# A change to a kernel

A Trainium2 kernel in raw Bass. Each change is traced through the code before it is run; then its result is given, and at the end why.

## The inputs

From the reference program:

~~~python
D_MODEL = 1024
BATCH = 1
SEQ = 2048
DEPTH = 1
DEC_BATCH = 8
DEC_SEQ = 1
PAST_LEN = 4096
PAGE_SIZE = 128
GLA_HEADS = 4
GLA_DV = D_MODEL // 2 // GLA_HEADS
GLA_DK = GLA_DV // 2
GLA_WIDTH = GLA_HEADS * GLA_DV
GLA_KWIDTH = GLA_HEADS * GLA_DK
GLA_RANK = 16
GLA_TAU = 16.0
GLA_CHUNK = 64
SWA_HEADS = 8
SWA_HD = 64
SWA_KV_HEADS = 2
SWA_GROUP = SWA_HEADS // SWA_KV_HEADS
SWA_WIDTH = SWA_HEADS * SWA_HD
SWA_KVWIDTH = SWA_KV_HEADS * SWA_HD
WINDOW = 128
MIX_WIDTH = GLA_WIDTH + SWA_WIDTH
EPS = 1e-6
NEG_INF = -1e30
SPLITS = (GLA_KWIDTH, GLA_KWIDTH, GLA_WIDTH, GLA_WIDTH, GLA_RANK,
          SWA_WIDTH, SWA_KVWIDTH, SWA_KVWIDTH, SWA_WIDTH)
IN_WIDTH = sum(SPLITS)
SPLIT_POINTS = [int(o) for o in np.cumsum(SPLITS)[:-1]]
kernel_name = "hymba_gla_swa_sink_step"
_drawn_inputs = setup_inputs
def setup_inputs(seed: int = 0) -> dict:
    key = jax.random.key(seed)
    ks = jax.random.split(key, 16)
    w_buf = min(WINDOW, PAST_LEN)
    f32 = jnp.float32
    return {
        "x_prompt": jax.random.normal(ks[0], (BATCH, SEQ, D_MODEL), f32),
        "x_sample": jax.random.normal(ks[1], (DEC_BATCH, DEC_SEQ, D_MODEL), f32),
        "state_gla": 0.5 * jax.random.normal(ks[2], (DEPTH, DEC_BATCH, GLA_HEADS, GLA_DK, GLA_DV), f32),
        "cache_win_k": jax.random.normal(ks[3], (DEPTH, DEC_BATCH, w_buf, SWA_KV_HEADS, SWA_HD), f32),
        "cache_win_v": jax.random.normal(ks[4], (DEPTH, DEC_BATCH, w_buf, SWA_KV_HEADS, SWA_HD), f32),
        "norm_in": 1.0 + 0.01 * jax.random.normal(ks[5], (DEPTH, D_MODEL), f32),
        "w_in": jax.random.normal(ks[6], (DEPTH, D_MODEL, IN_WIDTH), f32) * D_MODEL ** -0.5,
        "w_gate_up": jax.random.normal(ks[7], (DEPTH, GLA_RANK, GLA_KWIDTH), f32) * GLA_RANK ** -0.5,
        "b_gate": 0.1 * jax.random.normal(ks[8], (DEPTH, GLA_KWIDTH), f32),
        "gla_norm": 1.0 + 0.01 * jax.random.normal(ks[9], (DEPTH, GLA_DV), f32),
        "attn_sinks": 0.5 * jax.random.normal(ks[10], (DEPTH, SWA_HEADS), f32),
        "w_out": jax.random.normal(ks[11], (DEPTH, MIX_WIDTH, D_MODEL), f32) * MIX_WIDTH ** -0.5,
        "norm_f": 1.0 + 0.01 * jax.random.normal(ks[12], (D_MODEL,), f32),
    }
def setup_inputs(seed=0):
    import zlib
    import numpy as np
    out = dict(_drawn_inputs(seed))
    spreads = {}
    factors = {'norm_in': 3.645, 'gla_norm': 40.334, 'attn_sinks': 64.0, 'norm_f': 33.31}
    for name, (base, spread) in spreads.items():
        noise = np.random.default_rng([zlib.crc32(name.encode()), seed]).standard_normal(out[name].shape)
        drawn = base * np.exp(spread * noise) if base else spread * noise
        out[name] = __import__('jax').numpy.asarray(drawn.astype(out[name].dtype))
    for name, factor in factors.items():
        out[name] = (out[name] * factor).astype(out[name].dtype)
    return out
~~~

## The kernel

This version passes the check below. Parts that the changes do not touch are left out, as marked.

~~~python
from contextlib import ExitStack
import concourse.bass as bass
from concourse import mybir
F32 = mybir.dt.float32
F16 = mybir.dt.float16
BF16 = mybir.dt.bfloat16
I32 = mybir.dt.int32
ALU = mybir.AluOpType
ACT = mybir.ActivationFunctionType
AX = mybir.AxisListType
P = 128
D = 1024
DT = D // P
# ... lines 14 to 19 left out
FT = HG * DK // P
# ... lines 21 to 29 left out
OUT_GROUPS = 2
# ... lines 31 to 39 left out
STAGE_OF = [0, 1, 2, 3, 0, 2, 1, 0]
# ... lines 41 to 44 left out
    def __init__(self, off, j=None):
        self.off, self.j = off, j
# ... lines 47 to 61 left out
class Events:
    def __init__(self, sem, names):
        self.sem, self.names = sem, names
    def at(self, name, t):
        return t.n * len(self.names) + (self.names.index(name) + 1)
    def wait(self, eng, name, t):
        if not (t.static and t.off < 0):
            eng.wait_ge(self.sem, self.at(name, t))
class Ring:
# ... lines 71 to 84 left out
    def wait_full(self, eng, name, t):
        if self._in_head(t):
            eng.wait_ge(self.full, self.head.index((name, t.off)) + 1)
        else:
            eng.wait_ge(self.full, t.n * len(self.order) + (self._index(name, t) + 1))
    def wait_freed(self, eng, name, t):
        who = dict(self._list(t))[name]
        if self._in_head(t):
            before = self.head[:self.head.index((name, t.off)) + 1]
            eng.wait_ge(self.freed[who], sum(1 for u, _ in before if dict(self.order)[u] == who))
# ... lines 95 to 97 left out
        eng.wait_ge(self.freed[who], t.n * total + rank)
    def wait_free(self, eng, name, t):
        if self._in_head(t):
            i = self.head.index((name, t.off))
            if i >= 2:
                before, n = self.head[i - 2]
                self.wait_freed(eng, before, Tile(n))
            return
        i = self._index(name, t)
        if i >= 2:
            self.wait_freed(eng, self._list(t)[i - 2][0], t)
        else:
            self.wait_freed(eng, self.order[len(self.order) + i - 2][0], t + -1)
# ... lines 111 to 115 left out
def hymba_step_kernel(nc, xT_d, xq_d, xsT_d, xs_d, w_d, gin_d, gout_d, wgu_d, bg_d, sink_d, normf_d, normfT_d,
                      state_d, kcT_d, vc_d, sinks_s_d, ident_d, tri_d, lvl_d, leafscan_d, band_d, older_d, window_d,
                      y_d, ys_d, Sp_d, kp_d, vp_d, Ss_d, ksT_d, vs_d):
    with ExitStack() as ctx:
        def sb(name, shape, dt=F32):
            return ctx.enter_context(nc.sbuf_tensor(name, shape, dt))
        def sem(name):
            return ctx.enter_context(nc.semaphore(name))
        w_region = sb("w_in_hi_lo", [P, DT * IN_W])
        w_half = w_region[:, :].bitcast(F16).rearrange("p (s d c) -> p s d c", s=2, d=DT)
        w_hi, w_lo = w_half[:, 0], w_half[:, 1]
        wo_hi = sb("w_out_hi", [P, DT, D], F16)
        wo_lo = sb("w_out_lo", [P, DT, D], F16)
        xT = sb("xT", [P, DT, P])
        u_hi = sb("u_hi", [P, 2, DT, P], F16)
        u_lo = sb("u_lo", [P, 2, DT, P], F16)
        xq = sb("x_rows", [P, D])
        gq = sb("gla_q", [P, 2, FT, P])
        gk = sb("gla_k", [P, 2, FT, P])
        gv = sb("gla_v", [P, 2, HG * DV])
        sq = sb("win_q", [P, 2, GRP, P])
        kwin = sb("win_k", [P, 2, 2 * P])
        vwin = sb("win_v", [P, 2, 2, P])
        glow = sb("g_low", [P, 2, RANK])
        S_bd = sb("gla_state", [P, FT, 2, DV])
        normf = sb("norm_f", [P, D])
        normfT = sb("norm_f_T", [P, DT])
        flex = sb("flex", [P, 8192])
        stage = [flex[:, 4096 * s:4096 * s + 4096] for s in range(2)]
        stage += [w[:, :, :].rearrange("p d c -> p (d c)").bitcast(F32) for w in (wo_hi, wo_lo)]
        at = [0]
        def part(n):
            at[0] += n
            return flex[:, at[0] - n:at[0]]
        xres = part(D)
        QE = part(4 * FT * P).rearrange("p (l f h c) -> p l f h c", l=4, f=FT, h=2)
        gates = part(D)
        PT = part(2 * 2 * 2 * P).rearrange("p (s h k c) -> p s h k c", s=2, h=2, k=2)
        KST = part(HG * DK)
        at[0] = 4096
        EX = part(8 * FT * P).rearrange("p (s f c) -> p s f c", s=8, f=FT)
        PR = part(2 * 2 * P).rearrange("p (s h c) -> p s h c", s=2, h=2)
        QL = part(FT * P).rearrange("p (f c) -> p f c", f=FT)
        AT = part(HG * P).rearrange("p (h c) -> p h c", h=HG)
        bsum = part(FT * P).rearrange("p (f c) -> p f c", f=FT)
        assert at[0] <= 8192
        lsum = sb("decay_sum_leaf", [P, FT, P])
        ogT_hi = sb("ogT_hi", [P, DT, P], F16)
        ogT_lo = sb("ogT_lo", [P, DT, P], F16)
        junk = sb("junk", [P, D], BF16)
        glT = sb("g_lowT", [RANK, P])
        ident = sb("ident", [P, P])
        band = sb("band_bf16", [P, 2, P], BF16)
        older = sb("older_key", [P, P])
        window = sb("window_mask", [P, 2, P])
        leafmask = sb("leaf_mask", [P, P])
        lvlmask = sb("level_mask", [P, 4, DK])
        leafscan = sb("leaf_scan", [P, 2, P])
        diag = sb("rstd_diag", [P, P])
        gin = sb("norm_in", [P, DT])
        gout = sb("gla_norm", [P, DT])
        wgu = sb("w_gate_up", [RANK, HG * DK])
        bg = sb("b_gate", [P, FT])
        sink = sb("sinks", [P, 8])
        nsink = sb("neg_sinks", [P, 8])
        wabs = sb("w_abs", [P, 2, DT])
        wcol = sb("w_col", [P, 4])
        gs = sb("w_scale", [P, 2, DT])
        inv = sb("inv_scale", [P, NG])
        invq = sb("inv_scale_q", [P, 2])
        ones = sb("ones", [P, 1])
        xst = sb("x_stat", [P, 2, 8])
        ost = sb("o_stat", [P, 8, HG])
        hst = sb("h_stat", [P, 8])
        wst = sb("win_stat", [P, 6, 8])
        amax = sb("row_max", [P, 4])
        isc = sb("row_unscale", [P, 2])
        dec = sb("chunk_decay", [P, FT])
        banks = [ctx.enter_context(nc.psum_tensor(f"bank{i}", [P, 512], F32)) for i in range(8)]
        accS, accG = banks[6], banks[7]
        const_in = sem("const_in")
        w_in_sem = [sem(f"w_staged_{i}") for i in range(4)]
        xT_in = sem("xT_in")
        xq_in = sem("xq_in")
        xres_in = sem("xres_in")
        y_out = sem("y_out")
        tail_out = sem("tail_out")
        w_row = sem("w_rowmax_done")
        w_max = sem("w_max_done")
        w_scaled = sem("w_scale_done")
        w_dve = sem("w_dve_steps")
        w_hi_done = sem("w_hi_done")
        w_lo_done = sem("w_lo_done")
        w_lo_pool = sem("w_lo_pool")
        w_in_place = sem("w_scaled_in_place")
        w_hi_pool = sem("w_hi_for_pool")
        first_in = sem("first_in")
        ones_set = sem("ones_set")
        init = sem("init_done")
        pj = Ring(banks[0:2], sem("proj_full"), {"act": sem("proj_freed_act"), "dve": sem("proj_freed_dve")},
                  [("bc", "dve"), ("gqk", "act"), ("sq", "act"), ("sklow", "dve"), ("gv", "dve"),
                   ("gg", "act"), ("sg", "act")],
                  [("bc", "dve"), ("gqk", "act"), ("sq", "act"), ("sklow", "dve"), ("gv", "dve"), ("low", "act"),
                   ("gates", "act"), ("z", "dve"), ("kt", "dve"), ("kv0", "dve"), ("kv1", "dve"), ("sc0", "dve"),
                   ("sc1", "dve"), ("kv2", "dve"), ("kv3", "dve"), ("pT", "dve"), ("pv", "dve"), ("o", "dve"),
                   ("ss", "dve"), ("y", "dve"), ("hs", "dve")],
                  [("bc", 0), ("gqk", 0), ("bc", 1), ("sq", 0), ("sklow", 0), ("gqk", 1), ("sq", 1), ("gv", 0),
                   ("sklow", 1), ("gv", 1), ("gg", 0), ("sg", 0), ("gg", 1), ("sg", 1)])
        at_ring = Ring(banks[2:4], sem("attn_full"), {"act": sem("attn_freed_act"), "dve": sem("attn_freed_dve")},
                       [("s0", "dve"), ("s1", "dve"), ("s2", "dve"), ("s3", "dve"),
                        ("leaf0", "dve"), ("leaf1", "dve"), ("L1", "dve"), ("L2", "dve"),
                        ("y0", "dve"), ("y1", "dve")])
        tr = Ring(banks[4:6], sem("turn_full"), {"act": sem("turn_freed_act"), "dve": sem("turn_freed_dve")},
                  [("glT", "act"), ("z", "dve"), ("pt0", "dve"), ("pt1", "dve"), ("pt2", "dve"), ("pt3", "dve"),
                   ("KST", "act"), ("SU", "dve"), ("og0", "dve"), ("og1", "dve")])
        act_u = Events(sem("act_norm"), ["ssq", "ln", "exp", "hi"])
        dve_u = Events(sem("dve_norm"), ["ms", "n0", "n1", "rstd", "diag", "lo"])
        act_g = Events(sem("act_gla"), ["az", "ez", "l1", "leaf", "E"])
        dve_g = Events(sem("dve_gla"), ["mz", "la", "lc", "scan", "D", "leaf", "Q", "QF", "L16"])
        pool_g = Events(sem("pool_gla"), ["leaf", "D"])
        pool_w = Events(sem("pool_win"), ["gs"])
        win_kept = Events(sem("window_kept"), ["win"])
        dve_w = Events(sem("dve_win"), ["m0", "m1", "m2", "m3", "esi", "den", "rden"])
        act_w = Events(sem("act_win"), ["p0", "p1", "p2", "p3", "es"])
        pe_pv = Events(sem("pe_pv"), ["pv0", "pv1", "pv2", "pv3"])
        pe_o = Events(sem("pe_gla_out"), ["o"])
        dve_o = Events(sem("dve_out"), ["sg", "amw", "oms", "on0", "on1", "orstd", "gg", "am", "amc", "rsc", "gsc0",
                                        "gsc1", "isc", "hms", "hn0", "hn1", "hr", "y"])
        act_o = Events(sem("act_out"), ["oss", "oln", "oexp", "hi0", "hi1", "hss", "hln", "hexp"])
        kT_in = sem("sample_keys_in")
        v_in = sem("sample_values_in")
        state_in = sem("sample_state_in")
        sx_in = sem("sample_x_in")
        smp = {"act": Events(sem("sample_act"), ["az", "ez", "l1", "a", "exp", "oln", "oexp", "hln", "hexp"]),
               "dve": Events(sem("sample_dve"), [
                   "mz", "km", "qz", "q2", "la", "kT", "qsz", "qs", "mx0", "mx", "nm", "esi", "sum", "den", "rden",
                   "pn", "sq", "n0", "n1", "rstd", "on", "gg", "am", "amc", "rsc", "rscs", "og", "hi", "lo",
                   "isc", "h0", "h1", "hsq", "hsum", "hn0", "hn1", "hr", "hn", "out"]),
               "pool": Events(sem("sample_pool"), ["am"])}
        w_at = [0]
        def wpart(n):
            w_at[0] += n
            return w_region[:, w_at[0] - n:w_at[0]]
        s_state = wpart(NS * FT * DV).rearrange("p (b f c) -> p b f c", b=NS, f=FT)
        s_kT = wpart(NS * P).rearrange("p (b c) -> p b c", b=NS)
        s_v = wpart(NS * P).rearrange("p (b c) -> p b c", b=NS)
        s_km = wpart(NS * HG * DK).rearrange("p (b c) -> p b c", b=NS)[0:NS]
        s_kt = wpart(HG * DK)[0:NS]
        s_q2 = wpart(HG * NS).rearrange("p (f b h) -> p f b h", f=FT, b=NS)
        s_z = wpart(6 * FT * NS).rearrange("p (s f b) -> p s f b", s=6, f=FT)
        s_qs = wpart(NS * 8).rearrange("p (b h) -> p b h", b=NS)
        s_p = wpart(NS * P).rearrange("p (b c) -> p b c", b=NS)[0:8]
        s_st = wpart(8 * NS).rearrange("p (s b) -> p s b", s=8)[0:8]
        s_pT = wpart(NS * 8).rearrange("p (b h) -> p b h", b=NS)
        s_gates = wpart(DT * NS).rearrange("p (d b) -> p d b", d=DT)
        s_og = wpart(DT * NS).rearrange("p (d b) -> p d b", d=DT)
        s_ogh = wpart(DT * NS // 2).bitcast(F16).rearrange("p (d b) -> p d b", d=DT)
        s_ogl = wpart(DT * NS // 2).bitcast(F16).rearrange("p (d b) -> p d b", d=DT)
        s_x = wpart(DT * NS).rearrange("p (d b) -> p d b", d=DT)
        s_y = wpart(DT * NS).rearrange("p (d b) -> p d b", d=DT)
        s_h2 = wpart(DT * NS).rearrange("p (d b) -> p d b", d=DT)
        s_on = wpart(7 * NS * HG).rearrange("p (s c) -> p s c", s=7)
        s_am = wpart(6 * NS).rearrange("p (s b) -> p s b", s=6)
        s_hn = wpart(6 * NS).rearrange("p (s b) -> p s b", s=6)
        s_sink = sb("sample_sinks", [8, 2])
        s_knew = sb("sample_k_new", [P, NS])
        s_vnew_t = sb("sample_v_new", [NS, P])
        s_vnew = s_vnew_t[:, :]
        def after(eng, step):
            who, name = step.split("_")
            smp[who].wait(eng, name, Tile(0))
        def head(u, i):
            return (u // 2 * 2 + i) * KVH + u % 2
        def w_slice(g, w_in, w_out):
            if g < len(GROUPS):
                return w_in[:, :, COL[GROUPS[g][0]]:COL[GROUPS[g][0]] + GROUPS[g][1]]
            c = (g - len(GROUPS)) * D // OUT_GROUPS
            return w_out[:, :, c:c + D // OUT_GROUPS]
        def group_width(g):
# ... lines 295 to 302 stand in the diff
            o = EX[:, l].rearrange("p f (b c) -> p (f b) c", c=2 * s)
            mid = b[:, :, s - 1:s].broadcast_to([P, FT * P // (2 * s), s])
            E.tensor_tensor(o[:, :, 0:s], mid, b[:, :, 0:s], ALU.subtract)
            return E.tensor_tensor(o[:, :, s:2 * s], b[:, :, s:2 * s], mid, ALU.subtract)
        block = ctx.enter_context(nc.Block())
        def iterations(eng, body):
            body(Tile(0))
            with eng.Fori(0, (NT - 4) // 2) as j:
                body(Tile(1, j))
                body(Tile(2, j))
            for n in range(NT - 3, NT - 1):
                body(Tile(n))
        @block.sync
        def _(sp):
            def load_x(t):
                n = t.tokens
                if not (t.static and t.off < 1):
                    dve_u.wait(sp, "lo", t + -1)
                if t.sample:
                    sp.dma_start(xT[:, :, 0:n], xsT_d).then_inc(xT_in, 16)
                else:
                    sp.dma_start(xT[:, :, :], xT_d[bass.ds(t.n, 1)].rearrange("a p d c -> (a p) d c")
                                 ).then_inc(xT_in, 16)
                if not (t.static and t.off < 1):
                    act_u.wait(sp, "ssq", t + -1)
                src = xs_d if t.sample else xq_d[bass.ds(t.n, 1)].rearrange("a p c -> (a p) c")
                sp.dma_start(xq[0:n, :], src).then_inc(xq_in, 16)
            def load_w(g):
                n = group_width(g)
                off = DT * (COL[GROUPS[g][0]] if g < len(GROUPS) else IN_W + (g - len(GROUPS)) * D // OUT_GROUPS)
                before = [b for b in range(g) if STAGE_OF[b] == STAGE_OF[g]]
# ... lines 334 to 341 stand in the diff
            load_x(Tile(1))
            for g in LOAD_ORDER[2:4]:
                load_w(g)
            for dst, src in ((gout[:, :], gout_d), (wgu[:, :], wgu_d), (bg[:, :], bg_d), (sink[:, :], sink_d), (normf[:, :], normf_d),
                             (leafmask[:, :], tri_d), (lvlmask[:, :, :], lvl_d), (leafscan[:, :, :], leafscan_d),
                             (band[:, :, :], band_d), (older[:, :], older_d),
                             (window[:, :, :], window_d), (s_sink[:, 0:1], sinks_s_d),
                             (normfT[:, :], normfT_d)):
                sp.dma_start(dst, src).then_inc(const_in, 16)
            for g in LOAD_ORDER[4:]:
                load_w(g)
            sp.wait_ge(w_lo_done, NG)
            sp.wait_ge(w_lo_pool, NG)
            sp.wait_ge(w_hi_done, NG)
            def body(t):
                n = t.tokens
                if not (t.static and t.off == 0):
                    sp.wait_ge(y_out, t.n * 16)
                sp.dma_start(xres, xq_d[bass.ds(t.n, 1)].rearrange("a p c -> (a p) c")).then_inc(xres_in, 16)
                if not (t.static and t.off + 2 > NT):
                    load_x(t + 2)
                dve_o.wait(sp, "y", t)
                sp.dma_start(y_d[bass.ds(t.n, 1)].rearrange("a p c -> (a p) c"), xres).then_inc(y_out, 16)
            iterations(sp, body)
            t, s = Tile(NT - 1), Tile(NT)
            sp.wait_ge(y_out, t.n * 16)
            sp.dma_start(xres, xq_d[bass.ds(t.n, 1)].rearrange("a p c -> (a p) c")).then_inc(xres_in, 16)
            pj.wait_full(sp, "gates", s)
            sp.dma_start(s_kT, kcT_d).then_inc(kT_in, 16)
            sp.dma_start(s_state, state_d).then_inc(state_in, 16)
            sp.dma_start(s_v[0:P - 1], vc_d).then_inc(v_in, 16)
            pj.wait_freed(sp, "sklow", s)
            sp.dma_start(s_v[P - 1:P], s_vnew).then_inc(v_in, 16)
            sp.dma_start(s_x, xsT_d).then_inc(sx_in, 16)
            for kv in range(KVH):
                sp.dma_start(kp_d[kv], kwin[HD * kv:HD * kv + HD, t.p, P:2 * P]).then_inc(tail_out, 16)
            sp.dma_start(vp_d, vwin[:, t.p, 1, :]).then_inc(tail_out, 16)
            sp.wait_ge(v_in, 32)
            sp.dma_start(vs_d, s_v).then_inc(tail_out, 16)
            tr.wait_freed(sp, "SU", t)
            for h in range(HG):
                r, f = DK * (h % 2), h // 2
                sp.dma_start(Sp_d[h], S_bd[r:r + DK, f, h % 2, :]).then_inc(tail_out, 16)
            sp.wait_ge(kT_in, 16)
            after(sp, "dve_kT")
            sp.dma_start(ksT_d, s_kT).then_inc(tail_out, 16)
            pj.wait_freed(sp, "kv3", s)
            sp.dma_start(Ss_d, s_state).then_inc(tail_out, 16)
            dve_o.wait(sp, "y", t)
            sp.dma_start(y_d[bass.ds(t.n, 1)].rearrange("a p c -> (a p) c"), xres).then_inc(y_out, 16)
            after(sp, "dve_out")
            sp.dma_start(ys_d, s_y).then_inc(tail_out, 16)
            sp.wait_ge(y_out, 16 * NT)
            sp.wait_ge(tail_out, 16 * (HG + KVH + 1 + 3 + 1))
        @block.tensor
        def _(pe):
            def split_product(out, terms, start=True, stop=True):
                last = len(terms) - 1
                for i, (a_hi, a_lo, b_hi, b_lo) in enumerate(terms):
                    nc.tensor.matmul(out, a_hi, b_hi, start=start and i == 0, stop=False)
                    nc.tensor.matmul(out, a_hi, b_lo, start=False, stop=False)
                    mm = nc.tensor.matmul(out, a_lo, b_hi, start=False, stop=stop and i == last)
                return mm
            def bc(t):
                n = t.tokens
                pj.wait_free(pe, "bc", t)
                dve_u.wait(pe, "diag", t)
                nc.tensor.matmul(pj.bank("bc", t)[:, 0:n], ones[0:n, :].broadcast_to([n, P]), diag[0:n, 0:n],
                                 start=True, stop=True).then_inc(pj.full, 1)
            def features(t, bank, at_, c0, ntile, step=P):
                n = t.tokens
                for f in range(ntile):
                    c = c0 + f * P
                    mm = split_product(bank[:, at_ + f * step:at_ + f * step + n],
                                       [(w_hi[:, d, c:c + P], w_lo[:, d, c:c + P],
                                         u_hi[:, t.p, d, 0:n], u_lo[:, t.p, d, 0:n]) for d in range(DT)])
                return mm
            def rows(t, bank, at_, c0, width, d0=0, d1=DT):
# ... lines 420 to 428 left out
            def proj(t, name, d1=DT):
# ... lines 430 to 440 left out
                elif name == "gates":
                    mm = features(t, bank, 0, COL["gg"], DT, step=NS)
# ... lines 443 to 508 left out
            def level_scores(t, name, l0):
# ... lines 510 to 512 left out
                for l in range(2):
                    for f in range(FT):
                        c = (l * FT + f) * P
                        mm = nc.tensor.matmul(bank[:, c:c + P], EX[:, l0 + l, f, :],
                                              QE[:, l0 + l, f].rearrange("p h c -> p (h c)"), start=True, stop=True)
# ... lines 518 to 630 left out
            def s_sum(name, step, src):
                bank = s_begin(name)
                after(pe, step)
# ... lines 634 to 650 left out
            pe.wait_ge(init, 1)
# ... lines 652 to 741 left out
        def _(act):
# ... lines 743 to 836 left out
            def split_w(g):
# ... lines 838 to 841 left out
                src, hi = staged(g), w_slice(g, w_hi, wo_hi)
# ... lines 843 to 883 left out
            for dst, src in ((ident[:, :], ident_d), (gin[:, :], gin_d)):
                act.dma_start(dst, src).then_inc(first_in, 16)
# ... lines 886 to 969 left out
        def _(dve):
# ... lines 971 to 1043 left out
            def factors(t):
# ... lines 1045 to 1048 left out
                for l, s in enumerate(LEVELS):
                    for h in range(2):
                        r = h * DK
                        late = lambda ap: ap.rearrange("p f (b c) -> p f b c", c=2 * s)[:, :, :, s:2 * s]
                        V.tensor_tensor(QE[r:r + DK, l, :, h, :].rearrange("p f (b c) -> p f b c", c=s),
# ... lines 1054 to 1121 left out
                V.tensor_tensor(PT[:, u % 2], bcast(tr.bank(f"pt{u}", t)[:, 0:2 * P].rearrange(
                    "p (h c) -> p h c", h=2), 2, 2), bcast(window[:, :, :], 1, 2), ALU.mult
                                ).then_inc(tr.freed["dve"], 1)
            def denominators(t):
                at_ring.wait_freed(dve, "s3", t)
                V.tensor_tensor(wst[:, 2, :], wst[:, 0, :], sink[:, :], ALU.add).then_inc(dve_w.sem, 1)
                act_w.wait(dve, "es", t)
                V.tensor_tensor(wst[:, 4, :], wst[:, 1, :], wst[:, 2, :], ALU.add).then_inc(dve_w.sem, 1)
                dve_w.wait(dve, "den", t)
                V.reciprocal(wst[:, 5, :], wst[:, 4, :]).then_inc(dve_w.sem, 1)
            def gate_window(t):
                n = t.tokens
                pool_w.wait(dve, "gs", t)
                pe_pv.wait(dve, "pv3", t)
                V.tensor_tensor(gates[0:n, 512:1024], gates[0:n, 512:1024], accS[0:n, :], ALU.mult
                                ).then_inc(dve_o.sem, 1)
                dve_o.wait(dve, "sg", t)
                V.tensor_reduce(amax[0:n, 0:1], gates[0:n, 512:1024], AX.X, ALU.max, apply_absolute_value=True
                                ).then_inc(dve_o.sem, 1)
            def mean_heads(t):
                o = ost[0:t.tokens]
                act_o.wait(dve, "oss", t)
                V.tensor_scalar(o[:, 1, :], o[:, 0, :], 1.0 / DV, EPS, ALU.mult, ALU.add).then_inc(dve_o.sem, 1)
            def gate_gla(t):
                n = t.tokens
                o = ost[0:n]
                act_o.wait(dve, "oexp", t)
                rsqrt_step(dve_o, ["on0", "on1", "orstd"], o[:, 1, :], o[:, 3, :], o[:, 4, :], o[:, 5, :], t)
                pj.wait_freed(dve, "gg", t)
                for h in range(HG):
                    g = gates[0:n, h * DV:h * DV + DV]
                    gg = V.scalar_tensor_tensor(out=g, in0=accG[0:n, h * DV:h * DV + DV], scalar=o[:, 5, h:h + 1],
                                                in1=g, op0=ALU.mult, op1=ALU.mult)
                gg.then_inc(dve_o.sem, 1)
            def scale_rows(t):
                n = t.tokens
                a = amax[0:n]
                dve_o.wait(dve, "gg", t)
                V.tensor_reduce(a[:, 1:2], gates[0:n, 0:512], AX.X, ALU.max, apply_absolute_value=True
                                ).then_inc(dve_o.sem, 1)
                dve_o.wait(dve, "am", t)
                V.tensor_scalar(a[:, 2:3], a[:, 0:1], a[:, 1:2], 1e-30, ALU.max, ALU.max).then_inc(dve_o.sem, 1)
                dve_o.wait(dve, "amc", t)
                V.reciprocal(a[:, 3:4], a[:, 2:3]).then_inc(dve_o.sem, 1)
                dve_o.wait(dve, "rsc", t)
                for g in range(2):
                    c = g * 512
                    V.tensor_scalar(gates[0:n, c:c + 512], gates[0:n, c:c + 512], a[:, 3:4], O_TOP, ALU.mult,
                                    ALU.mult).then_inc(dve_o.sem, 1)
                V.tensor_scalar(isc[0:n, :], inv[0:n, NG - 2:NG], a[:, 2:3], 1.0 / O_TOP, ALU.mult, ALU.mult
                                ).then_inc(dve_o.sem, 1)
            def take_out(t, g):
                n = t.tokens
                act_o.wait(dve, f"hi{g}", t)
                bank = tr.bank(f"og{g}", t)[:, :].rearrange("p (f c) -> p f c", f=4)
                V.tensor_tensor(ogT_lo[:, 4 * g:4 * g + 4, 0:n], bank[:, :, 0:n], ogT_hi[:, 4 * g:4 * g + 4, 0:n],
                                ALU.subtract).then_inc(tr.freed["dve"], 1)
            def residual(t, groups=range(OUT_GROUPS)):
                n = t.tokens
                dve.wait_ge(xres_in, (t.n + 1) * 16)
                dve_o.wait(dve, "isc", t)
                for g in groups:
                    at_ring.wait_full(dve, f"y{g}", t)
                    x = xres[0:n, g * 512:g * 512 + 512]
                    V.scalar_tensor_tensor(out=x, in0=at_ring.bank(f"y{g}", t)[0:n, :], scalar=isc[0:n, g:g + 1],
                                           in1=x, op0=ALU.mult, op1=ALU.add).then_inc(at_ring.freed["dve"], 1)
            def final_norm(t):
                n = t.tokens
                h = hst[0:n]
                act_o.wait(dve, "hss", t)
                V.tensor_scalar(h[:, 1:2], h[:, 0:1], 1.0 / D, EPS, ALU.mult, ALU.add).then_inc(dve_o.sem, 1)
                act_o.wait(dve, "hexp", t)
                rsqrt_step(dve_o, ["hn0", "hn1", "hr"], h[:, 1:2], h[:, 3:4], h[:, 4:5], h[:, 5:6], t)
                V.scalar_tensor_tensor(out=xres[0:n, :], in0=xres[0:n, :], scalar=h[:, 5:6], in1=normf[0:n, :],
                                       op0=ALU.mult, op1=ALU.mult).then_inc(dve_o.sem, 1)
            def w_gain(g):
                return (gin if g < len(GROUPS) else gout)[:, :]
            def max_w(g):
# ... lines 1200 to 1207 stand in the diff
                V.tensor_reduce(wcol[:, 0:1], wabs[:, s, :], AX.X, ALU.max, apply_absolute_value=True
                                ).then_inc(w_row, 1)
            def scale_w(g):
                dve.wait_ge(w_max, g + 1)
                V.tensor_scalar(wcol[:, 2:3], wcol[:, 1:2], 1.0 / W_TOP, 1e-30, ALU.mult, ALU.max).then_inc(w_dve, 1)
                dve.wait_ge(w_dve, 4 * g + 3)
                V.reciprocal(wcol[:, 3:4], wcol[:, 2:3]).then_inc(w_dve, 1)
                c = 1.0 / U_SCALE if g < len(GROUPS) else 1.0
                V.tensor_scalar(inv[:, g:g + 1], wcol[:, 2:3], c, None, ALU.mult)
                if g < 2:
                    V.tensor_scalar(invq[:, g:g + 1], wcol[:, 2:3], c * DK ** -0.5, None, ALU.mult)
                dve.wait_ge(w_dve, 4 * g + 4)
                V.tensor_scalar(gs[:, g % 2, :], w_gain(g), wcol[:, 3:4], None, ALU.mult).then_inc(w_scaled, 1)
            def lo_w(g, d0, d1):
                dve.wait_ge(w_hi_done, g + 1)
                for d in range(d0, d1):
                    lo = V.scalar_tensor_tensor(out=w_slice(g, w_lo, wo_lo)[:, d], in0=staged(g)[:, d],
                                                scalar=gs[:, g % 2, d:d + 1], in1=w_slice(g, w_hi, wo_hi)[:, d],
                                                op0=ALU.mult, op1=ALU.subtract)
                if d1 == DVE_TILES[g]:
                    lo.then_inc(w_lo_done, 1)
            S = Tile(NT)
            def s_done(ins):
                ins.then_inc(smp["dve"].sem, 1)
            def s_freed(ins):
                ins.then_inc(pj.freed["dve"], 1)
            def s_take_z():
                pj.wait_full(dve, "z", S)
                for f in range(FT):
                    z = V.tensor_scalar(s_z[:, 0, f, :], pj.bank("z", S)[:, f * NS:f * NS + NS], bg[:, f:f + 1], None,
                                        ALU.add)
                s_freed(z)
                pj.wait_freed(dve, "z", S)
                s_done(V.tensor_scalar(s_z[:, 2], s_z[:, 0], 0.0, None, ALU.min))
            def s_take_keys():
                pj.wait_full(dve, "kt", S)
                s_freed(V.tensor_copy(s_kt, pj.bank("kt", S)[0:NS, 0:HG * DK]))
                pj.wait_freed(dve, "kt", S)
                s_done(V.tensor_tensor(s_km, bcast(s_kt, 1, NS), bcast(ident[0:NS, 0:NS], 2, HG * DK), ALU.mult))
            def s_queries():
                s_done(V.memset(s_q2, 0.0))
                after(dve, "dve_qz")
                for h in range(2):
                    r = h * DK
                    q = V.tensor_copy(s_q2[r:r + DK, :, :, h], gq[r:r + DK, S.p, :, 0:NS])
                s_done(q)
            def s_log_decay():
                after(dve, "act_l1")
                s_done(V.tensor_tensor(s_z[:, 3], s_z[:, 2], s_z[:, 1], ALU.subtract))
            def s_window():
                dve.wait_ge(kT_in, 16)
                s_done(V.tensor_copy(s_kT[:, :, P - 1:P], s_knew[:, :].unsqueeze(2)))
                s_done(V.memset(s_qs, 0.0))
                after(dve, "dve_qsz")
                for h in range(KVH):
                    r = h * HD
                    q = V.tensor_copy(s_qs[r:r + HD, :, GRP * h:GRP * h + GRP],
                                      sq[r:r + HD, S.p, :, 0:NS].rearrange("p f b -> p b f"))
                s_done(q)
            def s_row_max():
                for i in range(2):
                    pj.wait_full(dve, f"sc{i}", S)
                    s_done(V.tensor_reduce(s_st[:, 0, 4 * i:4 * i + 4], pj.bank(f"sc{i}", S)[0:8, :].rearrange(
                        "p (b c) -> p b c", b=4), AX.X, ALU.max, negate=True))
                after(dve, "dve_mx")
                s_done(V.tensor_scalar(s_st[:, 1, :], s_st[:, 0, :], s_sink[:, 1:2], None, ALU.min))
                after(dve, "dve_nm")
                for i in range(2):
                    s_freed(V.tensor_tensor(s_p[:, 4 * i:4 * i + 4, :], pj.bank(f"sc{i}", S)[0:8, :].rearrange(
                        "p (b c) -> p b c", b=4), bcast(s_st[:, 1, 4 * i:4 * i + 4], 2, P), ALU.add))
                s_done(V.tensor_scalar(s_st[:, 2, :], s_st[:, 1, :], s_sink[:, 0:1], None, ALU.add))
            def s_normalise():
                after(dve, "act_exp")
                s_done(V.tensor_reduce(s_st[:, 4, :], s_p, AX.X, ALU.add))
                after(dve, "dve_sum")
                s_done(V.tensor_tensor(s_st[:, 5, :], s_st[:, 4, :], s_st[:, 3, :], ALU.add))
                after(dve, "dve_den")
                s_done(V.reciprocal(s_st[:, 6, :], s_st[:, 5, :]))
# ... lines 1286 to 1327 left out
            def s_split_out():
                after(dve, "dve_gg")
                pj.wait_freed(dve, "pv", S)
                s_done(V.tensor_reduce(s_am[:, 0, :], s_og.rearrange("p d b -> p b d"), AX.X, ALU.max,
                                       apply_absolute_value=True))
# ... lines 1333 to 1335 left out
                s_done(V.reciprocal(s_am[:, 3, :], s_am[:, 2, :]))
                after(dve, "dve_rsc")
                s_done(V.tensor_scalar(s_am[:, 4, :], s_am[:, 3, :], O_TOP, None, ALU.mult))
                after(dve, "dve_rscs")
                s_done(V.tensor_tensor(s_og, s_og, bcast(s_am[:, 4, :], 1, DT), ALU.mult))
                after(dve, "dve_og")
                s_done(V.tensor_copy(s_ogh, s_og))
                after(dve, "dve_hi")
                s_done(V.tensor_tensor(s_ogl, s_og, s_ogh, ALU.subtract))
                s_done(V.tensor_scalar(s_am[:, 5, :], s_am[:, 2, :], 1.0 / O_TOP, None, ALU.mult))
            def s_residual():
                pj.wait_full(dve, "y", S)
                dve.wait_ge(sx_in, 16)
                after(dve, "dve_isc")
                s_freed(V.tensor_tensor(s_y, pj.bank("y", S)[:, 0:DT * NS].rearrange("p (d b) -> p d b", d=DT),
                                        bcast(s_am[:, 5, :], 1, DT), ALU.mult))
                pj.wait_freed(dve, "y", S)
                half = DT // OUT_GROUPS
                for g in range(OUT_GROUPS):
                    k = slice(g * half, g * half + half)
                    s_done(V.scalar_tensor_tensor(out=s_y[:, k], in0=s_y[:, k],
                                                  scalar=inv[:, len(GROUPS) + g:len(GROUPS) + g + 1], in1=s_x[:, k],
                                                  op0=ALU.mult, op1=ALU.add))
                after(dve, "dve_h1")
                s_done(V.tensor_tensor(s_h2, s_y, s_y, ALU.mult))
                after(dve, "dve_hsq")
                s_done(V.tensor_reduce(s_hn[:, 0, :], s_h2.rearrange("p d b -> p b d"), AX.X, ALU.add))
                pj.wait_full(dve, "hs", S)
                s_freed(V.tensor_scalar(s_hn[:, 1, :], pj.bank("hs", S)[:, 0:NS], 1.0 / D, EPS, ALU.mult, ALU.add))
            def s_final_norm():
                after(dve, "act_hexp")
                rsqrt_step(smp["dve"], ["hn0", "hn1", "hr"], s_hn[:, 1, :], s_hn[:, 3, :], s_hn[:, 4, :],
                           s_hn[:, 5, :], Tile(0))
                s_done(V.tensor_tensor(s_y, s_y, bcast(s_hn[:, 5, :], 1, DT), ALU.mult))
                after(dve, "dve_hn")
                s_done(V.tensor_tensor(s_y, s_y, bcast(normfT[:, :], 2, NS), ALU.mult))
            V.memset(ones[:, :], 1.0).then_inc(ones_set, 1)
            dve.wait_ge(first_in, 16 * 2)
            mean_square(Tile(0))
            norm_x(Tile(0))
            scale_u(Tile(0))
            max_w(0)
            scale_w(0)
            split_u(Tile(0))
            max_w(1)
            for g in range(NG):
                if g == NG - 1:
                    dve.wait_ge(w_lo_done, g)
                    dve.wait_ge(w_lo_pool, g)
                    take_z(Tile(0))
                    row_max(Tile(0), 0)
                    row_max(Tile(0), 1)
                    sums(Tile(0))
                lo_w(g, 0, 2)
                if g + 1 < NG:
                    scale_w(g + 1)
                lo_w(g, 2, DVE_TILES[g])
                if g == 2:
                    split_u(Tile(1))
                if g + 2 < NG:
                    max_w(g + 2)
                if g == 0:
                    mean_square(Tile(1))
                if g == 1:
                    dve.wait_ge(const_in, 16 * 13)
                    V.tensor_scalar(s_sink[:, 1:2], s_sink[:, 0:1], -1.0, None, ALU.mult)
                    V.tensor_scalar(nsink[:, :], sink[:, :], -1.0, None, ALU.mult)
                    V.memset(kwin[:, 0, 0:P], 0.0)
                    V.memset(vwin[:, 0, 0, :], 0.0)
                    V.memset(S_bd[:, :, :, :], 0.0).then_inc(init, 1)
                    norm_x(Tile(1))
                    scale_u(Tile(1))
                if g == 2:
                    take_kv(Tile(0))
                if g == 4:
                    take_gv(Tile(0))
                    take_kv(Tile(1))
                if g == 5:
# ... lines 1414 to 1420 stand in the diff
                if not early:
                    take_z(t)
                    row_max(t, 0)
                    row_max(t, 1)
                    sums(t)
                take_pt(t, 0)
                take_pt(t, 1)
# ... lines 1428 to 1433 stand in the diff
                if not early:
                    take_kv(nxt)
                take_pt(t, 3)
                assemble_leaves(t)
                denominators(t)
                assemble_levels(t)
                if not early:
                    take_gv(nxt)
                if not (t.static and t.off + 2 > NT):
                    mean_square(t + 2)
                gate_window(t)
                mean_heads(t)
                update_state(t)
                gate_gla(t)
                scale_rows(t)
                take_out(t, 0)
                take_out(t, 1)
                if not (t.static and t.off + 2 > NT):
                    norm_x(t + 2)
                if not (t.static and t.off + 2 > NT):
                    scale_u(t + 2)
                    split_u(t + 2)
                residual(t)
                final_norm(t)
            iterations(dve, body)
            t = Tile(NT - 1)
            take_z(t)
            row_max(t, 0)
            row_max(t, 1)
            sums(t)
            take_pt(t, 0)
            take_pt(t, 1)
            take_kv(S)
            row_max(t, 2)
            row_max(t, 3)
            take_gv(S)
            factors(t)
            take_pt(t, 2)
            take_pt(t, 3)
            s_take_z()
            assemble_leaves(t)
            denominators(t)
            assemble_levels(t)
            s_take_keys()
            s_queries()
            s_log_decay()
            s_window()
            gate_window(t)
            mean_heads(t)
            update_state(t)
            gate_gla(t)
            scale_rows(t)
            s_states(0)
            s_states(1)
            take_out(t, 0)
            take_out(t, 1)
            s_row_max()
            s_normalise()
            s_states(2)
            s_states(3)
            s_take_probs()
            s_gate_window()
            s_squares()
            residual(t, [0])
            s_gate_gla()
            s_split_out()
            residual(t, [1])
            final_norm(t)
            s_residual()
            s_final_norm()
        @block.gpsimd
        def _(pool):
            G = nc.gpsimd
            def lo_w(g):
                d = DVE_TILES[g]
                pool.wait_ge(w_hi_pool, g + 1)
                G.tensor_tensor(w_slice(g, w_lo, wo_lo)[:, d:DT], staged(g)[:, d:DT],
                                w_slice(g, w_hi, wo_hi)[:, d:DT], ALU.subtract).then_inc(w_lo_pool, 1)
# ... lines 1512 to 1548 left out
def kernel(**inputs):
# ... lines 1550 to 1559 left out
    half = D // OUT_GROUPS
    w_all = np.concatenate([rows(w_in[:, c]) for c in cols]
                           + [rows(w_out[:, g * half:g * half + half]) for g in range(OUT_GROUPS)], axis=1)
# ... lines 1563 to 1621 left out
~~~

## The check

Each version is built for the chip and then run in the instruction-level simulator with its race detector on. The run must end, and the outputs must be finite and agree with the reference within bounds. A version can fail by a data race, a semaphore race, a deadlock, NaN or inf, wrong values, a read of memory that it has not written, or a refusal by the build. The simulator fills memory that was never written with NaN and refuses most reads of bytes that still belong to an earlier tile.

## Change 1, to the kernel above

~~~diff
--- before.py
+++ after.py
@@ -295,8 +295,9 @@
             return GROUPS[g][1] if g < len(GROUPS) else D // OUT_GROUPS
         def staged(g):
             return stage[STAGE_OF[g]][:, 0:DT * group_width(g)].rearrange("p (d c) -> p d c", d=DT)
-        def wait_staged(eng, g):
-            eng.wait_ge(w_in_sem[STAGE_OF[g]], 16 * (STAGE_OF[:g].count(STAGE_OF[g]) + 1))
+        def wait_staged(eng, g, half=1):
+            loads = STAGE_OF[:g].count(STAGE_OF[g]) + (1 if STAGE_OF[g] == STAGE_OF[0] else 0)
+            eng.wait_ge(w_in_sem[STAGE_OF[g]], 16 * (loads + half))
         def level_differences(E, l):
             s = LEVELS[l]
             b = bsum[:, :, :].rearrange("p f (b c) -> p (f b) c", c=2 * s)
@@ -334,8 +335,11 @@
                 if before:
                     for split in (w_hi_done, w_lo_done, w_lo_pool):
                         sp.wait_ge(split, before[-1] + 1)
-                sp.dma_start(staged(g).rearrange("p d c -> p (d c)"), w_d[:, off:off + DT * n]
-                             ).then_inc(w_in_sem[STAGE_OF[g]], 16)
+                dst = staged(g).rearrange("p d c -> p (d c)")
+                step = DT * n // (2 if g == 0 else 1)
+                for c in range(0, DT * n, step):
+                    sp.dma_start(dst[:, c:c + step], w_d[:, off + c:off + c + step]
+                                 ).then_inc(w_in_sem[STAGE_OF[g]], 16)
             load_x(Tile(0))
             load_w(0)
             load_w(1)
@@ -1200,8 +1204,14 @@
                 s = g % 2
                 if g >= 1:
                     dve.wait_ge(w_scaled, g)
+                if g == 0:
+                    wait_staged(dve, g, 0)
+                    V.tensor_reduce(wabs[:, s, 0:DT // 2], staged(g)[:, 0:DT // 2], AX.X, ALU.max,
+                                    apply_absolute_value=True)
+                d = DT // 2 if g == 0 else 0
                 wait_staged(dve, g)
-                V.tensor_reduce(wabs[:, s, :], staged(g), AX.X, ALU.max, apply_absolute_value=True).then_inc(w_dve, 1)
+                V.tensor_reduce(wabs[:, s, d:DT], staged(g)[:, d:DT], AX.X, ALU.max, apply_absolute_value=True
+                                ).then_inc(w_dve, 1)
                 dve.wait_ge(w_dve, 4 * g + 1)
                 V.tensor_tensor(wabs[:, s, :], wabs[:, s, :], w_gain(g), ALU.mult).then_inc(w_dve, 1)
                 dve.wait_ge(w_dve, 4 * g + 2)
@@ -1414,7 +1424,6 @@
                     take_gv(Tile(1))
             dve.wait_ge(w_lo_done, NG)
             dve.wait_ge(w_lo_pool, NG)
-            V.memset(QE, 0.0).then_inc(init, 1)
             def body(t):
                 nxt = t + 1
                 early = t.static and t.off == 0
@@ -1428,6 +1437,7 @@
                 row_max(t, 2)
                 row_max(t, 3)
                 if early:
+                    V.memset(QE, 0.0).then_inc(init, 1)
                     dve.wait_ge(init, 2)
                 factors(t)
                 take_pt(t, 2)
~~~

### Trace

1. The diff, hunk by hunk.
 - `wait_staged` gains `half=1`. The count becomes `16 * (loads + half)`, with one extra load for groups staged in slot 0. It touches `w_in_sem[0..3]`.
 - `load_w` splits group 0's DMA into two column halves, both incrementing `w_in_sem[STAGE_OF[g]]` by 16. It touches `stage[0]`, that is `flex[:, 0:4096]`.
 - `max_w(0)` waits with `half=0`, reduces d 0 to 3 into `wabs[:, 0, 0:4]`, then waits with `half=1` and reduces d 4 to 7. It touches `wabs` and `w_dve`.
 - The QE memset that follows the `w_lo_done` and `w_lo_pool` waits goes away.
 - The same memset reappears in `body` under `if early:`, just before `dve.wait_ge(init, 2)` and `factors(t)`.

2. Counts for the staging semaphores. `STAGE_OF = [0, 1, 2, 3, 0, 2, 1, 0]`, so slot 0 serves groups 0, 4 and 7.
 - Its DMAs now number 2, 1 and 1, reaching 32, 48 and 64.
 - The full waits: g=0 gives loads 0+1, value 32. g=4 gives loads 1+1, value 48. g=7 gives loads 2+1, value 64. All three match.
 - Slot 1: g=1 gives 16, g=6 gives 32. Slot 2: g=2 gives 16, g=5 gives 32. Slot 3: g=3 gives 16. These match one DMA each.
 - A caller that passes no `half` gets the full count, so a Scalar-side wait through this helper would also be for 32 at g=0. No count is unreachable, so nothing hangs here.

3. The two destination pieces. `dst` is `staged(0)` flattened with d outermost, of length `DT * n` = 8n. `step` is 4n, so the first DMA covers columns 0 to 4n-1, which is d 0 to 3, and the second covers 4n to 8n-1, d 4 to 7. The source offsets `off + c` advance by the same step. `staged(g)[:, 0:DT // 2]` is exactly the first piece. For the other groups `step` is 8n and the loop runs once. Shapes and bounds hold.

4. Can the half wait be met by the wrong bytes? The call is `wait_staged(dve, g, 0)` with g=0: loads = 0 + 1, half = 0, so the Vector queue waits for `w_in_sem[0] >= 16`.
 - The issuing side is `for c in range(0, DT * n, step): sp.dma_start(...).then_inc(w_in_sem[STAGE_OF[g]], 16)`. For g=0 `before` is empty, so nothing waits ahead of the loop, and nothing stands between the two iterations. Both DMAs are in flight together, each adding 16 to one semaphore.
 - Their order on the Sync queue is order of issue. The Trainium skill's DMA page (DMA: Bandwidth & Descriptors) states that a DMA's 16 is a sum over up to 16 engines finishing independently, and that with two DMAs in flight on one semaphore the lower wait can pass before the earlier one has landed, because the later one's early completions fill the count. It asks for one semaphore per in-flight slot.
 - In numbers: the first half may have posted 15 with one engine's rows outstanding, and the second half may have posted 1 from another engine. The semaphore reads 16 while some partitions of d 0 to 3 are unwritten. The same page also says completion is not FIFO per issuing engine.

5. Does another line close that? Before the first reduce the Vector queue has waited on `ones_set`-era work, `first_in`, and the input tile's normalisation. None of these is signalled by a weight DMA. The `if g >= 1` wait on `w_scaled` is skipped. The wait for 32 comes only after the first reduce has been issued. So the value 16 is the only thing that guards `V.tensor_reduce(wabs[:, s, 0:DT // 2], staged(g)[:, 0:DT // 2], ...)`. The suspicion stays open: it is a wait that increments of different DMAs can meet, and the data read behind it is unordered as a consequence.

6. How the other multi-DMA semaphores here are used, as a contrast.
 - `const_in` takes 13 DMAs and is waited at `16 * 13`. `first_in` takes 2 and is waited at 32. `tail_out` is waited only at its total.
 - `v_in` is waited at 32 in the printed Sync code after both loads.
 - `load_x(Tile(1))` waits on `dve_u` "lo" of tile 0 before its `xT_in` DMA, so tile 0's load has already been consumed. The row load waits on `act_u` "ssq" likewise.
 - `load_w(4)` waits for `w_hi_done`, `w_lo_done` and `w_lo_pool` at 1, which follow use of the complete group 0.
 The half wait is therefore the only printed wait at an intermediate value while two DMAs run on one semaphore.

7. The `w_dve` ladder. The first reduce of g=0 has no increment; the second has `.then_inc(w_dve, 1)`, and `dve.wait_ge(w_dve, 4 * g + 1)` follows. Does the multiply read `wabs[:, 0, 0:4]` too early? The skill describes the Vector queue as strict FIFO, and its read-after-write warning names a wait or an intervening Vector op as the cure. The second reduce intervenes and is waited for. The two reduces write disjoint columns. Per group the count remains 4: reduce, multiply, scale, reciprocal. This closes.

8. The moved memset. `QE` sits at flex columns 1024 to 2047 plus the rest of its part: 4 * FT * P columns after `xres`, inside `stage[0]`. The last stager there is group 7, whose splits are covered by `dve.wait_ge(w_lo_done, NG)` and `dve.wait_ge(w_lo_pool, NG)`, both kept ahead of `body`. `early` is `t.static and t.off == 0`, true only for `body(Tile(0))`, so `init` gets its second increment once. The Vector queue waits for `init` 2 before `factors`, which fills half the blocks.
 - The PE reads QE in `level_scores`, after factors' product; its printed `pe.wait_ge(init, 1)` is met by the state memset at g=1. The lines between are left out, but no printed wait for 2 elsewhere is stranded. Nothing in `row_max` or `take_pt` as printed touches QE. This closes on the printed lines.

9. Weighing. Counts, shapes, the increment ladder and the memset's order all hold. What remains is the wait for 16 on `w_in_sem[0]`. It is present on every schedule as a structure, since both DMAs are issued with nothing between them, and it precedes all main-loop work. The stale read of `stage[0]` is a consequence that depends on timing, whereas the ambiguous wait does not. A race detector should meet it first as a semaphore race, with a data race as the second possibility.

Verdict before the run: it fails with a semaphore race (chance of passing: 9 in 100).

### Result

The version failed with a semaphore race.

~~~text
SemaphoreRace: DVE (I-4931) waits for semaphore $101 w_staged_0 >= 16, which can be met by SP (I-54) (incremented it to 16) and also by SP (I-55) (incremented it to 32): on hardware the wait may pass after either.
~~~

## Trying a fix

Step 4 found it: DVE's I-4931 is the `half=0` wait for 16, while SP's I-54 and I-55 are group 0's two unordered loads on `w_staged_0`. Each load needs its own semaphore, and every full wait for group 0 must cover both.

~~~diff
--- before.py
+++ after.py
@@ -196,4 +196,5 @@
         const_in = sem("const_in")
         w_in_sem = [sem(f"w_staged_{i}") for i in range(4)]
+        w_first_half = sem("w_first_half")
         xT_in = sem("xT_in")
         xq_in = sem("xq_in")
@@ -297,6 +298,8 @@
             return stage[STAGE_OF[g]][:, 0:DT * group_width(g)].rearrange("p (d c) -> p d c", d=DT)
         def wait_staged(eng, g, half=1):
-            loads = STAGE_OF[:g].count(STAGE_OF[g]) + (1 if STAGE_OF[g] == STAGE_OF[0] else 0)
-            eng.wait_ge(w_in_sem[STAGE_OF[g]], 16 * (loads + half))
+            if g == 0:
+                eng.wait_ge(w_first_half, 16)
+            if half:
+                eng.wait_ge(w_in_sem[STAGE_OF[g]], 16 * (STAGE_OF[:g].count(STAGE_OF[g]) + 1))
         def level_differences(E, l):
             s = LEVELS[l]
@@ -340,5 +343,5 @@
                 for c in range(0, DT * n, step):
                     sp.dma_start(dst[:, c:c + step], w_d[:, off + c:off + c + step]
-                                 ).then_inc(w_in_sem[STAGE_OF[g]], 16)
+                                 ).then_inc(w_first_half if g == 0 and c == 0 else w_in_sem[STAGE_OF[g]], 16)
             load_x(Tile(0))
             load_w(0)
~~~

`w_first_half` receives one increment of 16, so only the first load can meet the early wait. Full waits for group 0 require both semaphores; slot 0 returns to 16, 32 and 48 for groups 0, 4 and 7. One added semaphore should fit. The moved `QE` memset has not been reached by the check, so a left-out wait on `init` is the main remaining risk, judged small. Chance of passing: 87 in 100.

The patched version passed the check.

The run confirms that the semaphore race is gone; the patched version was not run on a chip. The patch cures the fault and keeps the early first reduce and both half loads. "every full wait for group 0 must cover both" is too strong: in `max_w(0)` the earlier `half=0` wait already covers `w_first_half`, so its repeat is redundant there. The forecast's risk about `init` rested on left-out lines.

## Why change 1 failed

By the Trainium skill's DMA page, a count below the combined total of two DMAs in flight on one semaphore does not identify the first. Before the change, one load filled each stage at a time, and the split waits in `load_w` separated it from the next load there. The page reports stale partitions on trn2, in one test program; here a stale row maximum could give a wrong weight scale, an outcome not run.

The trace in hindsight. Step 4 decided it: two DMAs with no wait between them, one semaphore, a wait for 16. Step 5 showed no other guard.

Step 5 has no support in the printed lines for "has waited on `ones_set`-era work": the Vector queue increments `ones_set` there and does not wait on it.

Step 8 is false in "1024 to 2047 plus the rest of its part": with FT = 2 the part is 4 * 2 * 128 = 1024 columns, so 1024 to 2047 is all of it. Its claim about `row_max` "as printed" has no support, since the definition of `row_max` is left out and only part of `take_pt` is printed.

The patched version leaves the moved memset and the `w_dve` ladder alone and passes, so neither fails this check. The stale read that steps 4 and 9 name as a consequence loses its cause there.

To carry over. When several DMAs add to one semaphore and a consumer is to start after the first, check whether the later increments are ordered after the early wait or after the increments that it counts; issue order on one queue is not such an order. If they are not, only the wait for the combined total is sound on that semaphore, and an early wait needs a semaphore that the later DMAs do not increment.
